# A change to a kernel

A Trainium2 kernel in Tile. Each change is traced through the code before it is run; then its result is given, and at the end why.

## The inputs

From the reference program:

~~~python
D_MODEL = 1024
BATCH = 1
SEQ = 512
DEPTH = 1
GRID_W = 64
CTX_LEN = 256
N_MIX_GROUPS = 4
D_GROUP = D_MODEL // N_MIX_GROUPS
D_MIX = N_MIX_GROUPS * D_GROUP
A_HEADS = 4
A_QK = 32
A_V = D_GROUP // A_HEADS
Q_BLOCK = 128
ROPE_BASE = 10000.0
B_HEADS = 4
B_DIM = D_GROUP // B_HEADS
WIN_R = 8
WIN_C = 16
POOL_SIZES = (2, 4, 8, 16)
POOL_CH = D_GROUP // len(POOL_SIZES)
HY_CH = D_GROUP
HY_ORDER = 2
HY_SHORT = 3
HY_BANDS = 16
HY_EMB = 1 + 2 * HY_BANDS
HY_HIDDEN = 64
HY_SIN_FREQ = 1.0
HY_MIN_DECAY = math.log(1e-2) / 1.5
HY_MAX_DECAY = math.log(1e-2) / 0.3
D_IN = 2 * A_HEADS * 2 * A_QK + A_HEADS * A_V + 3 * B_HEADS * B_DIM + D_GROUP + (HY_ORDER + 1) * HY_CH
N_EXPERTS = 16
N_EXPERT_GROUPS = 4
TOPK_GROUPS = 1
TOP_K = 2
D_EXPERT = 512
EPS = 1e-6
kernel_name = 'hybrid_diffusion_parallel_heads_moe'
F32 = jnp.float32
_drawn_inputs = setup_inputs
def setup_inputs(seed: int = 0) -> dict:
    key = jax.random.key(seed)
    ks = iter(jax.random.split(key, 40))
    def nrm(shape, s):
        return s * jax.random.normal(next(ks), shape, F32)
    return {
        'x': nrm((BATCH, SEQ, D_MODEL), 1.0),
        'c': nrm((BATCH, D_MODEL), 1.0),
        'ctx': nrm((BATCH, CTX_LEN, D_MODEL), 1.0),
        'c_ctx': nrm((D_MODEL,), 1.0),
        'norm1_g': 1.0 + nrm((DEPTH, D_MODEL), 0.1),
        'norm2_g': 1.0 + nrm((DEPTH, D_MODEL), 0.1),
        'ada_w': nrm((DEPTH, D_MODEL, 6 * D_MODEL), 0.5 * D_MODEL ** -0.5),
        'ada_b': nrm((DEPTH, 6 * D_MODEL), 0.02),
        'w_in': nrm((DEPTH, D_MODEL, D_IN), D_MODEL ** -0.5),
        'w_out': nrm((DEPTH, D_MIX, D_MODEL), D_MIX ** -0.5),
        'a_lambda': nrm((DEPTH, 4, A_QK), 0.1),
        'a_subln_g': 1.0 + nrm((DEPTH, A_V), 0.1),
        'b_rpb': nrm((DEPTH, B_HEADS, 2 * WIN_R - 1, 2 * WIN_C - 1), 0.1),
        'pool_w': nrm((DEPTH, len(POOL_SIZES), POOL_CH, POOL_CH), POOL_CH ** -0.5),
        'pool_scale': 1.0 + nrm((DEPTH, D_GROUP), 0.1),
        'hy_short_w': nrm((DEPTH, HY_SHORT, (HY_ORDER + 1) * HY_CH), 0.5),
        'hy_short_b': nrm((DEPTH, (HY_ORDER + 1) * HY_CH), 0.02),
        'hy_f_w1': nrm((DEPTH, HY_EMB, HY_HIDDEN), HY_EMB ** -0.5),
        'hy_f_b1': nrm((DEPTH, HY_HIDDEN), 0.1),
        'hy_f_w2': nrm((DEPTH, HY_HIDDEN, HY_HIDDEN), HY_HIDDEN ** -0.5),
        'hy_f_b2': nrm((DEPTH, HY_HIDDEN), 0.1),
        'hy_f_w3': nrm((DEPTH, HY_HIDDEN, HY_ORDER * 2 * HY_CH), HY_HIDDEN ** -0.5),
        'hy_f_b3': nrm((DEPTH, HY_ORDER * 2 * HY_CH), 0.1),
        'hy_skip': nrm((DEPTH, HY_ORDER, HY_CH), 0.5),
        'router_w': nrm((D_MODEL, N_EXPERTS), D_MODEL ** -0.5),
        'router_b': nrm((N_EXPERTS,), 0.01),
        'moe_w1': nrm((DEPTH, N_EXPERTS, D_MODEL, D_EXPERT), D_MODEL ** -0.5),
        'moe_w3': nrm((DEPTH, N_EXPERTS, D_MODEL, D_EXPERT), D_MODEL ** -0.5),
        'moe_w2': nrm((DEPTH, N_EXPERTS, D_EXPERT, D_MODEL), D_EXPERT ** -0.5),
        'final_g': 1.0 + nrm((D_MODEL,), 0.1),
    }
def setup_inputs(seed=0):
    import zlib
    import numpy as np
    out = dict(_drawn_inputs(seed))
    spreads = {}
    factors = {'a_lambda': 8.0, 'b_rpb': 32.416, 'a_subln_g': 3.203, 'pool_scale': 3.227}
    for name, (base, spread) in spreads.items():
        noise = np.random.default_rng([zlib.crc32(name.encode()), seed]).standard_normal(out[name].shape)
        drawn = base * np.exp(spread * noise) if base else spread * noise
        out[name] = jnp.asarray(drawn.astype(out[name].dtype))
    for name, factor in factors.items():
        out[name] = (out[name] * factor).astype(out[name].dtype)
    return out
~~~

## The kernel

This version passes the check below. Parts that the changes do not touch are left out, as marked.

~~~python
import math
from contextlib import ExitStack
import concourse.bass as bass
import concourse.tile as tile
from concourse import mybir
from concourse._compat import with_exitstack
F32 = mybir.dt.float32
F32R = mybir.dt.float32r
I32 = mybir.dt.int32
AF = mybir.ActivationFunctionType
ALU = mybir.AluOpType
AX = mybir.AxisListType
PSUM = bass.MemoryType.PSUM
DRAM = bass.MemoryType.DRAM
S = 512
CTX = 256
D = 1024
NE = 16
EPS = 1e-6
ND, ND_LO = 2, 2
NS = NE + ND
NX = 8
NSM = 8
BIG = 1.0e30
TWO_PI_INV = 1.0 / (2.0 * math.pi)
MAGIC = 12582912.0
PI_A = 6.28125
PI_B = 0.0019350051879882812
PI_C = 3.0199159819567e-07
PI_MAX = 3.1415925
C_ID, C_ROT, C_BONE, C_ONES, C_LT = 0, 128, 256, 384, 512
C_IOTA = 640
C_TOK = 768
C_BEF = 772
C_VAL = 788
C_KEY = 796
NC_A = 812
OOB = 1024.0
HALF = 0.49609375
W_WIN = (0, 8, 24, 32)
@with_exitstack
def tile_hybrid_block(ctx, tc, ins, out):
    nc = tc.nc
    V, A, G, T, SY = nc.vector, nc.scalar, nc.gpsimd, nc.tensor, nc.sync
    def open_pool(name, side=None, space=None):
        st = ExitStack()
        kw = {"space": space} if space is not None else {"reuse_waits": "tile"}
        if side is not None:
            kw["side"] = side
        return st.enter_context(tc.tile_pool(name=name, bufs=1, **kw)), st
    def classes(pool, *sizes):
        def get(shape, dt, name, bufs=None):
            n = 4 * math.prod(shape[1:])
            for size, cnt in sizes:
                if n <= size:
                    return pool.tile(shape, dt, tag=f"c{size}", name=name, bufs=cnt)
            raise ValueError(name)
        return get
    def f(ap):
        return ap.bitcast(F32)
    def split(hi, lo, src, eng=None):
        A.copy(hi, src)
        (eng or V).tensor_sub(lo, src, f(hi))
    def mm3(ps, a, b, start, stop):
        T.matmul(ps, a[0], b[0], start=start, stop=False)
        T.matmul(ps, a[0], b[1], start=False, stop=False)
        T.matmul(ps, a[1], b[0], start=False, stop=stop)
    cst, _s = open_pool("cst", "left")
    ctx.enter_context(_s)
    rawp, _s = open_pool("rawp", "left")
    ctx.enter_context(_s)
    wsp, _s = open_pool("wsp", "left")
    ctx.enter_context(_s)
    dr = ctx.enter_context(tc.tile_pool(name="dr", bufs=1, space=DRAM))
    NRAW, NWH = 2, 2
    class Weights:
        def __init__(self, srcs, ahead=2, tags=("raw",)):
            self.srcs, self.ahead, self.tags = srcs, ahead, tags
            self.raw, self.hi, self.n = {}, {}, 0
        def load(self, upto):
            for i in range(len(self.raw), min(upto, len(self.srcs))):
                tag = self.tags[i % len(self.tags)]
                pool = rawp if tag == "raw" else wsp
                t = pool.tile([128, 2048], F32, tag=tag, name="raw", bufs=2)
                SY.dma_start(t, self.srcs[i][0])
                self.raw[i] = t
        def split(self, upto):
            for i in range(len(self.hi), min(upto, len(self.srcs))):
                self.load(i + 1)
                if not self.srcs[i][1]:
                    self.hi[i] = None
                    continue
                hi = wsp.tile([128, 2048], F32R, tag="wh", name="wh", bufs=NWH)
                lo = wsp.tile([128, 2048], F32R, tag="wl", name="wl", bufs=NWH)
                split(hi, lo, self.raw[i], self.srcs[i][1])
                self.hi[i] = [hi, lo]
        def next(self):
            self.n += 1
            return self.get(self.n - 1)
        def get(self, i):
            self.load(i + 1 + self.ahead)
            self.split(i + 1)
            if self.hi[i] is None:
                return self.raw[i]
            return self.hi[i]
    def run(g):
        for _ in g:
            pass
    def weave_n(main, fill):
        for n in main:
            for _ in range(n):
                next(fill, None)
        run(fill)
    def weave_part(main, fill):
        for n in main:
            for _ in range(n):
                next(fill, None)
    def chain(*gs):
        for g in gs:
            yield from g
    ca = cst.tile([128, NC_A], F32, name="ca")
# ... lines 122 to 131 left out
    vec = cst.tile([128, ins["vec"].shape[1]], F32, name="vec")
# ... lines 133 to 138 left out
    cvec = cst.tile([128, 8, 2], F32, name="cvec")
    SY.dma_start(cvec, ins["cc"])
    w1s = cst.tile([33, 64], F32, name="w1s")
    G.dma_start(w1s, ins["hw1"])
    w2s = cst.tile([64, 66], F32, name="w2s")
    G.dma_start(w2s, ins["hw2"])
    epsb = cst.tile([128, 1], F32, name="epsb")
    V.memset(epsb, EPS)
    xd, cd = ins["x"], ins["ctx"]
    kspec = dr.tile([2, 2, 128, 4, 256], F32, name="kspec")
    qd = dr.tile([2, 256, 512], F32, name="qd")
    kd = dr.tile([2, 256, 768], F32, name="kd")
    bqd = dr.tile([128, 2, 512], F32, name="bqd")
    bkd = dr.tile([128, 2, 768], F32, name="bkd")
    bvd = dr.tile([768, 256], F32, name="bvd")
    avd = dr.tile([768, 256], F32, name="avd")
    mixd = dr.tile([4, 128, 2, 2, 512], F32, name="mixd")
    rowd = dr.tile([4, 1024], F32, name="rowd")
    xld = dr.tile([512, 1024], F32, name="xld")
    hld = dr.tile([512, 1024], F32, name="hld")
    psx, psx_s = open_pool("psx", None, PSUM)
    pst, pst_s = open_pool("pst", None, PSUM)
    def xbank(name, shape=(128, 512)):
        return psx.tile(list(shape), F32, tag="x", name=name, bufs=2)
    def jbank(name, shape=(128, 512)):
        return psx.tile(list(shape), F32, tag="j", name=name, bufs=2)
    def tbank(name, shape=(128, 512)):
        return pst.tile(list(shape), F32, tag="t", name=name, bufs=2)
# ... lines 167 to 169 left out
    hT = [[htp.tile([128, 4, 512], F32R, name=f"ht{q}{i}") for i in range(2)] for q in range(2)]
    hC = [htp.tile([128, 8, 256], F32R, name=f"hc{q}") for q in range(2)]
    dftp, dftp_s = open_pool("dftp", "left")
    t1, t1_s = open_pool("t1", "right")
    def rstd_of(dst, ssq, n):
        A.activation(dst, ssq, AF.Sqrt, scale=1.0 / n, bias=epsb)
        V.reciprocal(dst, dst)
    def load_x(src, nt):
        xs = []
        for j in range(nt):
            t = t1.tile([128, 1024], F32, tag="xin", name="xin", bufs=6)
            SY.dma_start(t, src[j * 128:(j + 1) * 128, :])
            xs.append(t)
        return xs
    def norm_x(xs):
        nt = len(xs)
        rs = t1.tile([128, nt], F32, name=f"rs{nt}")
        for j in range(nt):
            s1 = t1.tile([128, 1024], F32, tag="xsq", name="xsq", bufs=1)
            A.activation(s1, xs[j], AF.Square, accum_out=rs[:, j:j + 1])
        rstd_of(rs, rs, 1024.0)
        for j in range(nt):
            V.tensor_scalar_mul(xs[j], xs[j], rs[:, j:j + 1])
    fp, fp_s = open_pool("fp", "left")
    fw = classes(fp, (1024, 1), (2048, 6), (4096, 7), (8192, 1))
    zt = fw([33, 512], F32, "zt")
    SY.dma_start(zt, ins["zt"])
# ... lines 197 to 205 left out
    dftf = [[dftp.tile([128, 2, 4, 128], F32R, name=f"fwd{ft}{q}") for q in range(2)] for ft in range(2)]
    def sine(dst, p, bias):
        u = fw([64, 512], F32, "su")
        k = fw([64, 512], F32, "sk")
        V.tensor_scalar(u, p, bias, None, op0=ALU.add)
        V.tensor_scalar(k, u, TWO_PI_INV, MAGIC, op0=ALU.mult, op1=ALU.add)
        V.tensor_scalar(k, k, MAGIC, None, op0=ALU.subtract)
        V.scalar_tensor_tensor(u, k, -PI_A, u, op0=ALU.mult, op1=ALU.add)
        V.scalar_tensor_tensor(u, k, -PI_B, u, op0=ALU.mult, op1=ALU.add)
        V.scalar_tensor_tensor(u, k, -PI_C, u, op0=ALU.mult, op1=ALU.add)
        V.tensor_scalar(u, u, PI_MAX, -PI_MAX, op0=ALU.min, op1=ALU.max)
        A.activation(dst, u, AF.Sin)
# ... lines 218 to 225 left out
        T.matmul(p, w2s[:, 0:64], h1, start=True, stop=True)
        h2 = fw([65, 512], F32, "h2")
        V.memset(h2[64:65, :], 1.0)
        sine(h2[0:64, :], p, w2s[:, 65:66])
        yield 1
        for n in range(2):
            hh = fw([128, 4, 2, 256], F32, "hh")
            sqs = fw([128, 2, 256], F32, "sqs")
            for j in range(4):
                p = xbank("f3")
                T.matmul(p, h2[:, j * 128:(j + 1) * 128], w3s[:, n * 512:(n + 1) * 512], start=True, stop=True)
                V.tensor_tensor(hh[:, j], p.rearrange("p (a c) -> p a c", a=2),
                                dec[:, j, None, :].to_broadcast([128, 2, 256]), op=ALU.mult)
                sq = fw([128, 2, 256], F32, "sq") if j else sqs
                A.activation(sq, hh[:, j], AF.Square)
                if j:
                    V.tensor_add(sqs, sqs, sq)
                if n == 0 and j in (1, 2):
                    for q in range(2):
                        G.dma_start(dftf[j - 1][q], ins["dftf"][:, j - 1, q])
                yield j % 2
            V.memset(hh[0:1, 0, 1, :], 0.0)
            hsp = {nm: [fw([128, 4, 256], F32R, f"h{nm}{q}") for q in range(2)] for nm in "sd"}
            for nm, op in (("s", ALU.add), ("d", ALU.subtract)):
                t = fw([128, 4, 256], F32, "hsd")
                (G if nm == "s" else V).tensor_tensor(t, hh[:, :, 0, :], hh[:, :, 1, :], op=op)
                split(hsp[nm][0], hsp[nm][1], t)
            yield 1
            ss = xbank("ss", (128, 256))
            for dd in range(2):
                T.matmul(ss, ones, sqs[:, dd, :], start=(dd == 0), stop=(dd == 1))
            rn = fw([128, 256], F32, "rn")
            A.activation(rn, ss, AF.Sqrt, bias=epsb)
            V.reciprocal(rn, rn)
            V.tensor_scalar_mul(rn, rn, 1.0 / 512.0)
            for ft in range(2):
                fwd = dftf[ft]
                pk = []
                for m in range(4):
                    p = xbank("fk", (128, 256))
                    for st in range(2):
                        j = (m % 2) * 2 + st
                        mm3(p, [w[:, st, m, :] for w in fwd], [w[:, j] for w in hsp["s" if m < 2 else "d"]],
                            st == 0, st == 1)
                    if m % 2 == 0:
                        t2 = fw([128, 2, 256], F32, "fk")
                        pk.append(t2)
                    V.tensor_tensor(t2[:, m % 2], p, rn, op=ALU.mult)
                    if m == 0:
                        V.scalar_tensor_tensor(t2[:, 0], skp[:, n], 1.0 / 512.0, t2[:, 0], op0=ALU.mult, op1=ALU.add)
                    yield m % 2
                k = fw([128, 4, 256], F32, "kt")
                G.tensor_add(k[:, 0, :], pk[0][:, 0], pk[0][:, 1])
                G.tensor_add(k[:, 1, :], pk[1][:, 0], pk[1][:, 1])
                G.tensor_sub(k[:, 2, :], pk[0][:, 0], pk[0][:, 1])
                G.tensor_sub(k[:, 3, :], pk[1][:, 1], pk[1][:, 0])
                G.dma_start(kspec[n, ft], k)
    sl = cst.tile([128, 8, 2], F32, name="sl")
    A.activation(sl, cvec, AF.Silu)
    pm = pst.tile([128, 32], F32, name="pm")
    md = cst.tile([128, 16, 2], F32, name="md")
    m1 = cst.tile([128, 8, 2], F32, name="m1")
    def ada1():
        for c in range(8):
            t = W1.next().rearrange("p (k n) -> p k n", k=8)
            p = jbank("ad", (2, 256))
            for k in range(8):
                T.matmul(p, sl[:, k, :], t[:, k, :], start=(k == 0), stop=(k == 7))
            r = t1.tile([2, 256], F32, tag="adr", name="adr", bufs=1)
            A.copy(r, p)
            for m in range(2):
                mt = c * 2 + m
                T.transpose(pm[:, mt * 2:mt * 2 + 2], r[:, m * 128:(m + 1) * 128], ident[0:2, 0:2])
            yield
        V.tensor_tensor(md, pm.rearrange("p (a b) -> p a b", b=2), adab[:, :, None].to_broadcast([128, 16, 2]),
                        op=ALU.add)
        V.tensor_scalar_add(m1, md[:, 8:16, :], 1.0)
        V.tensor_tensor(m1, m1, n1g[:, :, None].to_broadcast([128, 8, 2]), op=ALU.mult)
    def modulate(xs, vi):
        nt = len(xs)
        n = nt * 128
        for k in range(8):
            p = tbank("xt")
            for j in range(nt):
                T.transpose(p[:, j * 128:(j + 1) * 128], xs[j][:, k * 128:(k + 1) * 128], ident)
            hf = t1.tile([128, 512], F32, tag="hf", name="hf", bufs=2)
            if vi == 0:
                hi, lo = hT[0][k // 4][:, k % 4, :], hT[1][k // 4][:, k % 4, :]
            else:
                hi, lo = hC[0][:, k, :], hC[1][:, k, :]
            A.activation(hi, p[:, :n], AF.Identity, scale=m1[:, k, vi:vi + 1], bias=md[:, k, vi:vi + 1])
            V.tensor_scalar(hf[:, :n], p[:, :n], m1[:, k, vi:vi + 1], md[:, k, vi:vi + 1], op0=ALU.mult, op1=ALU.add)
            (G if k % 2 else V).tensor_sub(lo, hf[:, :n], f(hi))
            yield
    norm_x(xs_l)
    weave_n(filters(), ada1())
    xs_c = load_x(cd, 2)
    W1.load(9)
    norm_x(xs_c)
    run(modulate(xs_l, 0))
    W1.split(9)
    run(modulate(xs_c, 1))
    fp_s.close()
    t1_s.close()
    pst_s.close()
    pss, pss_s = open_pool("pss", None, PSUM)
    def sbank(name, shape=(128, 512)):
        return pss.tile(list(shape), F32, tag="t", name=name, bufs=4)
    def ada_acc(get, i):
        acc = get([128, 1024], F32, "acc")
        G.memset(acc, 0.0)
        SY.dma_start(acc[0:1, :], ins["adab2"][i:i + 1, :])
        return acc
    def ada_step(t, acc, c):
        for k in range(2):
            V.scalar_tensor_tensor(acc, t[:, k * 1024:(k + 1) * 1024], sl[:, c * 2 + k, 0:1], acc, op0=ALU.mult,
                                   op1=ALU.add)
    mcol = cst.tile([128, 2, 8], F32, name="mcol")
    def ada_fin(i, acc):
        for q in range(2):
            p = jbank("mr", (1, 512))
            T.matmul(p, ones[:, 0:1], acc[:, q * 512:(q + 1) * 512], start=True, stop=True)
            V.tensor_copy(acc[0:1, q * 512:(q + 1) * 512], p)
        A.dma_start(rowd[i:i + 1, :], acc[0:1, :])
        if i in (1, 2):
            p = jbank("rcol", (128, 8))
            for k in range(8):
                T.transpose(p[:, k:k + 1], acc[0:1, k * 128:(k + 1) * 128], ident[0:1, 0:1])
            V.tensor_copy(mcol[:, i - 1], p)
    GS = (7, 8, 1, 0, 2, 4, 6, 3, 5)
    ADA_AT = {8: (0, 0), 1: (0, 2), 0: (1, 0), 2: (1, 2), 4: (2, 0), 6: (2, 2), 3: (3, 0), 5: (3, 2)}
    srcs, at = [(ins["w_in"][GS[0]], G)], {GS[0]: 0}
    for g, nx in zip(GS, GS[1:] + (None,)):
        if nx is not None:
            at[nx] = len(srcs)
            srcs.append((ins["w_in"][nx], G))
        if g in ADA_AT:
            i, c0 = ADA_AT[g]
            at["a", i, c0] = len(srcs)
            srcs += [(ins["ada2"][i, c], None) for c in range(c0, c0 + 2)]
    at["wo"] = len(srcs)
    srcs += [(ins["w_out"][half * 2 + kh], G) for kh in (1, 0) for half in range(2)]
    W2 = Weights(srcs)
    acc_of = {}
    def mid(g, get):
        k = GS.index(g) + 1
        if k < len(GS):
            W2.split(at[GS[k]] + 1)
        if g in ADA_AT:
            i, c0 = ADA_AT[g]
            if c0 == 0:
                acc_of[i] = ada_acc(get, i)
            for c in range(2):
                ada_step(W2.get(at["a", i, c0] + c), acc_of[i], c0 + c)
            if c0 == 2:
                ada_fin(i, acc_of[i])
    def proj_w(g):
        w = W1.next() if g == 9 else W2.get(at[g])
        return [t.rearrange("p (k n) -> p k n", k=8) for t in w]
    def proj_T(g, with_ctx, use, get=None):
        w = proj_w(g)
        for m in range(2):
            pl = jbank("pl")
            for k in range(8):
                mm3(pl, [t[:, k, m * 128:(m + 1) * 128] for t in w], [hT[q][k // 4][:, k % 4, :] for q in range(2)],
                    k == 0, k == 7)
                if k % 2 == 1:
                    yield
            pc = None
            if with_ctx:
                pc = jbank("pc", (128, 256))
                for k in range(8):
                    mm3(pc, [t[:, k, m * 128:(m + 1) * 128] for t in w], [hC[q][:, k, :] for q in range(2)],
                        k == 0, k == 7)
                    if k % 4 == 3:
                        yield
            if m == 0:
                if g == 9:
                    W2.split(1)
                else:
                    mid(g, get)
            use(m, pl, pc)
    def proj_N(g, use, get):
        w = proj_w(g)
        for j in range(6):
            p = jbank("pn", (128, 256))
            for k in range(8):
                a = ([hT[q][k // 4][:, k % 4, j * 128:(j + 1) * 128] for q in range(2)] if j < 4 else
                     [hC[q][:, k, (j - 4) * 128:(j - 3) * 128] for q in range(2)])
                mm3(p, a, [t[:, k, :] for t in w], k == 0, k == 7)
                if k % 4 == 3:
                    yield
            if j == 2:
                mid(g, get)
            use(j, p)
    def put_mix(get, kt_, src):
        t = get([128, 2, 512], F32R, "mx")
        split(t[:, 0], t[:, 1], src)
        SY.dma_start(mixd[kt_ // 2, :, :, kt_ % 2, :], f(t[:]))
    hp_, hp_s = open_pool("hp", "left")
    hw = classes(hp_, (2048, 4), (4096, 3), (8192, 3))
    x1T = hp_.tile([128, 4, 256], F32, name="x1T")
    x2c = hp_.tile([128, 2, 512], F32, name="x2c")
    dfti = [[hp_.tile([128, 2, 2, 256], F32R, name=f"inv{par}{q}") for q in range(2)] for par in range(2)]
    pw_, pw_s = open_pool("pw", "right")
    pw = classes(pw_, (2048, 3), (4096, 2), (6144, 1))
    vt = hw([128, 2, 4, 256], F32R, "vt")
    def short_conv(u, g, m, pl):
        hb = pw([128, 512], F32, "hb")
        A.copy(hb.rearrange("p (r c) -> p c r", r=8), pl.rearrange("p (c r) -> p c r", r=8))
        ct = g * 2 + m
        A.activation(u, hb, AF.Identity, scale=shw[:, 6 + ct:7 + ct], bias=shb[:, ct:ct + 1])
        V.scalar_tensor_tensor(u[:, 1:512], hb[:, 0:511], shw[:, ct:ct + 1], u[:, 1:512], op0=ALU.mult, op1=ALU.add)
        V.scalar_tensor_tensor(u[:, 0:511], hb[:, 1:512], shw[:, 12 + ct:13 + ct], u[:, 0:511], op0=ALU.mult,
                               op1=ALU.add)
    def tr_time(u):
        p = sbank("ut")
        uu = u.rearrange("p (s q) -> p s q", q=2)
        for j in range(4):
            T.transpose(p[:, j * 128:(j + 1) * 128], uu[:, (j % 2) * 128:(j % 2) * 128 + 128, j // 2], ident)
        return p.rearrange("p (j c) -> p j c", j=4)
    def use_v(m, pl, pc):
        u = pw([128, 512], F32, "hu")
        short_conv(u, 2, m, pl)
        p = tr_time(u)
        split(vt[:, 0, :, m * 128:(m + 1) * 128], vt[:, 1, :, m * 128:(m + 1) * 128], p)
    def use_x1(m, pl, pc):
        u = pw([128, 512], F32, "hu")
        short_conv(u, 0, m, pl)
        p = tr_time(u)
        A.copy(x1T[:, :, m * 128:(m + 1) * 128], p)
    def use_x2(m, pl, pc):
        short_conv(x2c[:, m, :], 1, m, pl)
    W2.load(1)
    run(proj_T(9, False, use_v))
    for par in range(2):
        for q in range(2):
            G.dma_start(dfti[par][q], ins["dfti"][:, par, q])
    def spectra(n, src, ys, n0, n1):
        for ft in range(2):
            fwd = dftf[ft]
            K = hw([128, 4, 256], F32, "kt")
            SY.dma_start(K, kspec[n, ft])
            bank = xbank if ft == 0 else sbank
            pe, po = bank("pe"), bank("po")
            for par, pp in ((0, pe), (1, po)):
                for cs in range(2):
                    for st in range(2):
                        mm3(pp[:, cs * 256:(cs + 1) * 256],
                            [w[:, st, cs * 2 + par, :] for w in fwd],
                            [src[:, q, par * 2 + st, :] for q in range(2)], st == 0, st == 1)
            es = hw([128, 512], F32, "es")
            A.copy(es, pe)
            uu = hw([128, 512], F32, "uu")
            vv = hw([128, 512], F32, "vv")
            V.tensor_add(uu, es, po)
            V.tensor_sub(vv, es, po)
            yield n0 if ft == 0 else n1 // 2
            a, c, b, d = (K[:, i, :] for i in range(4))
            yr = hw([128, 4, 256], F32, "yr")
            t = hw([128, 4, 256], F32, "yt")
            V.tensor_mul(yr[:, 0], uu[:, :256], a)
            G.tensor_mul(t[:, 0], uu[:, 256:], c)
            V.tensor_mul(yr[:, 1], uu[:, :256], c)
            G.tensor_mul(t[:, 1], uu[:, 256:], a)
            V.tensor_mul(yr[:, 2], vv[:, :256], b)
            G.tensor_mul(t[:, 2], vv[:, 256:], d)
            V.tensor_mul(yr[:, 3], vv[:, :256], d)
            V.tensor_mul(t[:, 3], vv[:, 256:], b)
            V.tensor_sub(yr[:, 0], yr[:, 0], t[:, 0])
            V.tensor_add(yr[:, 1:3], yr[:, 1:3], t[:, 1:3])
            V.tensor_sub(yr[:, 3], yr[:, 3], t[:, 3])
            V.tensor_add(t[:, 0], yr[:, 0], yr[:, 2])
            G.tensor_sub(t[:, 1], yr[:, 1], yr[:, 3])
            V.tensor_sub(t[:, 2], yr[:, 0], yr[:, 2])
            G.tensor_add(t[:, 3], yr[:, 1], yr[:, 3])
            y = hw([128, 2, 4, 256], F32R, "ysp")
            split(y[:, 0], y[:, 1], t)
            ys.append(y)
            if ft == 1:
                yield n1 - n1 // 2
    def hyconv():
        ys = []
        yield from spectra(0, vt, ys, 4, 8)
        zt2 = hw([128, 2, 4, 256], F32R, "zt2")
        for par in range(2):
            p = xbank("pz")
            gi = dfti[par]
            for st in range(2):
                for ft in range(2):
                    for cs in range(2):
                        mm3(p[:, st * 256:(st + 1) * 256],
                            [gi[q][:, ft, cs, st * 128:(st + 1) * 128] for q in range(2)],
                            [ys[ft][:, q, par * 2 + cs, :] for q in range(2)],
                            ft == 0 and cs == 0, ft == 1 and cs == 1)
            z = hw([128, 2, 256], F32, "zz")
            V.tensor_mul(z, p.rearrange("p (s c) -> p s c", s=2), x1T[:, par * 2:par * 2 + 2, :])
            split(zt2[:, 0, par * 2:par * 2 + 2, :], zt2[:, 1, par * 2:par * 2 + 2, :], z)
            yield 1 if par == 0 else 4
        ys = []
        yield from spectra(1, zt2, ys, 4, 8)
        for m in range(2):
            p = xbank("py")
            for par in range(2):
                for ft in range(2):
                    for cs in range(2):
                        mm3(p[:, par * 256:(par + 1) * 256],
                            [ys[ft][:, q, par * 2 + cs, m * 128:(m + 1) * 128] for q in range(2)],
                            [dfti[par][q][:, ft, cs, :] for q in range(2)],
                            ft == 0 and cs == 0, ft == 1 and cs == 1)
            o = hw([128, 512], F32, "mo")
            for par in range(2):
                V.tensor_tensor(o.rearrange("p (c q r) -> p q r c", q=2, r=8)[:, par],
                                p[:, par * 256:(par + 1) * 256].rearrange("p (r c) -> p r c", r=8),
                                x2c[:, m, :].rearrange("p (r c q) -> p q r c", r=8, q=2)[:, par], op=ALU.mult)
            put_mix(hw, 6 + m, o)
            yield 2
    lp = cst.tile([128, 2, 32], F32, name="lp")
    lr = cst.tile([128, 4], F32, name="lr")
    lv4 = lamv.rearrange("p (a b c) -> p a b c", a=2, b=2)
    V.tensor_mul(lp, lv4[:, :, 0, :], lv4[:, :, 1, :])
    V.tensor_reduce(lr[:, 0:2], lp, axis=AX.X, op=ALU.add)
    A.activation(lr[:, 0:2], lr[:, 0:2], AF.Exp)
    V.tensor_sub(lr[:, 2:3], lr[:, 1:2], lr[:, 0:1])
    V.tensor_scalar_add(lr[:, 3:4], lr[:, 2:3], -0.2)
    nlam = lr[:, 3:4]
    def use_aqk(dst, rope, scale=1.0):
        def use(m, pl, pc):
            q = pw([128, 512], F32, "aq")
            A.activation(q, pl, AF.Copy, scale=scale)
            p = sbank("rp")
            T.matmul(p, rotp, q, start=True, stop=True)
            t = pw([128, 512], F32, "at")
            V.tensor_mul(t, p, rope[:, 1, :])
            G.tensor_mul(q, q, rope[:, 0, :])
            V.tensor_add(q, q, t)
            qs = pw([128, 2, 768], F32R, "aqs")
            split(qs[:, 0, :512], qs[:, 1, :512], q)
            n = 512
            if pc is not None:
                split(qs[:, 0, 512:], qs[:, 1, 512:], pc)
                n = 768
            for i in range(2):
                SY.dma_start(dst[i, m * 128:(m + 1) * 128, :], f(qs[:, i, :n]))
        return use
    def put_v(dst, get):
        def use(j, p):
            t = get([128, 256], F32, "bvs")
            (A.copy if j % 2 else V.tensor_copy)(t, p)
            SY.dma_start(dst[j * 128:(j + 1) * 128, :], t)
        return use
    def projA():
        rope = pw([128, 2, 512], F32, "rope")
        G.dma_start(rope, ins["rope"])
        yield from proj_T(7, False, use_x1, pw)
        yield from proj_T(8, False, use_x2, pw)
        yield from proj_T(1, True, use_aqk(kd, rope), pw)
        yield from proj_T(0, False, use_aqk(qd, rope, -(32 ** -0.5)), pw)
        yield from proj_N(2, put_v(avd, pw), pw)
    weave_n(hyconv(), projA())
    hp_s.close()
    dftp_s.close()
    pw_s.close()
    pss_s.close()
    pss, pss_s = open_pool("pss3", None, PSUM)
    NRB, NR2 = 2, 2
    rb_, rb_s = open_pool("rb", "left")
    ap_, ap_s = open_pool("ap", "left")
    aw = classes(ap_, (2048, 2), (4096, 2), (6144, 6))
    pw_, pw_s = open_pool("pc", "right")
    pw = classes(pw_, (2048, 3), (2112, 3), (4096, 4), (6144, 1))
    def attnA():
        avs = aw([128, 6, 256], F32, "av")
        SY.dma_start(avs, avd.rearrange("(j p) c -> p j c", p=128))
        tiles = [(h, qt) for h in range(4) for qt in range(4)]
        qk, ss, st = {}, {}, {}
        def load(h):
            qs = aw([96, 2, 512], F32R, "qst")
            ks = aw([96, 2, 768], F32R, "kst")
            for cmp in range(2):
                r0 = h * 64 + cmp * 32
                for i, (qi, ki) in enumerate(((0, 0), (1, 0), (0, 1))):
                    SY.dma_start(f(qs[i * 32:(i + 1) * 32, cmp, :]), qd[qi, r0:r0 + 32, :])
                    SY.dma_start(f(ks[i * 32:(i + 1) * 32, cmp, :]), kd[ki, r0:r0 + 32, :])
            qk[h] = (qs, ks)
        def scores(h, qt, cmp):
            qs, ks = qk[h]
            s = pss.tile([128, 1024], F32, tag="s", name="s", bufs=2)
            q = qs[:, cmp, qt * 128:(qt + 1) * 128]
            T.matmul(s[:, 0:512], q, ks[:, cmp, 0:512], start=True, stop=True)
            T.matmul(s[:, 512:768], q, ks[:, cmp, 512:768], start=True, stop=True)
            ss[h, qt, cmp] = s
        def av(h, qp, aT):
            po = xbank("poA", (128, 256))
            for c in range(6):
                T.matmul(po, avs[:, c, (h // 2) * 128:(h // 2 + 1) * 128], aT[:, c, :], start=(c == 0), stop=(c == 5))
            rr = slice((h % 2) * 64, (h % 2) * 64 + 64)
            A.copy(st["os"][rr, qp * 256:(qp + 1) * 256], po[rr, :])
        load(0)
        scores(0, 0, 0)
        scores(0, 0, 1)
        for ti, (h, qt) in enumerate(tiles):
            if qt == 0 and h + 1 < 4:
                load(h + 1)
            if qt == 0 and h % 2 == 0:
                st["os"] = aw([128, 512], F32, "oA")
            ml = cst.tile([128, 4], F32, tag="ml", name="ml", bufs=6)
# ... lines 633 to 680 left out
    def spill_b(m, shape, name, dst):
        if m == 0:
            near[name] = rb_.tile(shape, F32R, tag="rb", name=name + "0", bufs=NRB)
            return near[name], lambda: None
        t = pw(shape, F32R, name)
        return t, lambda: A.dma_start(dst, f(t[:]))
    def use_bk(m, pl, pc):
        t, put = spill_b(m, [128, 2, 768], "bk", bkd)
        split(t[:, 0, :512], t[:, 1, :512], pl)
        split(t[:, 0, 512:], t[:, 1, 512:], pc)
        put()
    def use_bq(m, pl, pc):
        q = pw([128, 512], F32, "bq")
        A.activation(q, pl, AF.Copy, scale=-0.125)
        t, put = spill_b(m, [128, 2, 512], "bq", bqd)
        split(t[:, 0], t[:, 1], q)
        put()
    icn = pw_.tile([128, 2, 512], F32, name="icn")
    G.dma_start(icn, ins["icnt"])
    pwt = cst.tile([128, 2, 128], F32, name="pwt")
    G.dma_start(pwt, ins["poolw"])
    late = []
    def use_pool(m, pl, pc):
        PAD = 8
# ... lines 705 to 723 left out
        def fin():
            p = jbank("pp")
            T.matmul(p, pwt[:, m, :], sm, start=True, stop=True)
            o = pw([128, 512], F32, "po")
            A.activation(o.rearrange("p (c r) -> p r c", r=8), p.rearrange("p (r c) -> p r c", r=8), AF.Copy,
                         scale=psc[:, m:m + 1])
            put_mix(pw, 4 + m, o)
# ... lines 731 to 735 left out
    def projB():
        yield from proj_T(4, True, use_bk, pw)
        yield from proj_T(6, False, use_pool, pw)
        for i, _ in enumerate(proj_T(3, False, use_bq, pw)):
            if i in (2, 3):
                late.pop(0)()
            yield
        yield from proj_N(5, put_v(bvd, pw), pw)
        W2.n = at["wo"]
    def attnB():
# ... lines 746 to 749 left out
        bp_, rel["bp"] = open_pool("bp", "right")
        bw = classes(bp_, (2048, 7), (4096, 8), (6144, 1))
        tiles = [(h, qt) for h in range(4) for qt in range(4)]
        ld, sB, st = {}, {}, {}
# ... lines 754 to 767 left out
        def load_bias(h):
            bias = bw([128, 4, 256], F32, "bias")
            SY.dma_start(bias, ins["bias"][h])
            ld["b", h] = bias
        def scores(h, qt):
            bq, bk, _, _ = ld[h // 2]
            rr = slice((h % 2) * 64, (h % 2) * 64 + 64)
            p = jbank("sB")
            w0 = W_WIN[qt] * 8
            for (o0, k0) in ((0, w0), (256, 512)):
                mm3(p[:, o0:o0 + 256], [bq[rr, q, qt * 128:(qt + 1) * 128] for q in range(2)],
                    [bk[rr, q, k0:k0 + 256] for q in range(2)], True, True)
            sB[h, qt] = p
# ... lines 781 to 784 left out
        for ti, (h, qt) in enumerate(tiles):
# ... lines 786 to 795 left out
            ml = cst.tile([128, 4], F32, tag="ml", name="ml", bufs=6)
# ... lines 797 to 832 left out
    def load_mix(pool, g):
        mixt[g] = pool.tile([128, 2, 2, 512], F32R, name=f"mix{g}")
        SY.dma_start(f(mixt[g][:]), mixd[g])
# ... lines 836 to 841 left out
    wd_, wd_s = open_pool("wd", "left")
    ww = classes(wd_, (2048, 3))
    g1b = wd_.tile([128, 1024], F32, name="g1b")
    xl = [wd_.tile([128, 1024], F32, name=f"xl{j}") for j in range(4)]
    rw = wd_.tile([128, 8, 16], F32, name="rw")
    n2b = wd_.tile([128, 1024], F32, name="n2b")
    def wo_unit(w, half, j, kh):
        p = psb.tile([128, 512], F32, tag="w", name="pw", bufs=4)
        for n, k in enumerate((2, 3, 0, 1) if kh == 1 else (0, 1, 2, 3)):
            mt = mixt[kh * 2 + k // 2]
            mm3(p, [mt[:, q, k % 2, j * 128:(j + 1) * 128] for q in range(2)],
                [w[q].rearrange("p (k n) -> p k n", k=4)[:, k, :] for q in range(2)], n == 0, n == 3)
        t = ww([128, 512], F32, "mo")
        V.tensor_mul(t, p, g1b[:, half * 512:(half + 1) * 512])
        xv = xl[j][:, half * 512:(half + 1) * 512]
        (G if kh == 1 else V).tensor_add(xv, xv, t)
# ... lines 858 to 879 left out
    wp_, wp_s = open_pool("wp", "right")
    we = classes(wp_, (512, 3), (2048, 2), (4096, 6))
    def brow(i, name):
        t = we([128, 1024], F32, name)
        SY.dma_start(t, rowd[i].partition_broadcast(128))
        return t
    lg = rt_.tile([128, 4, 16], F32, name="lg")
    rs2 = rt_.tile([128, 4], F32, name="rs2")
# ... lines 888 to 892 left out
    b16 = rt_.tile([128, 16], F32, name="b16")
# ... lines 894 to 896 left out
    rw2 = rt_.tile([128, 8, 16], F32, name="rw2")
# ... lines 898 to 902 left out
    def rlogit(j, half):
        p = xbank("tH")
        for i in range(4):
            k = half * 4 + i
            T.transpose(p[:, i * 128:(i + 1) * 128], xl[j][:, k * 128:(k + 1) * 128], ident)
        ht = we([128, 4, 128], F32, "htr")
        A.copy(ht, p.rearrange("p (c q) -> p c q", q=128))
        if half == 0:
            plT[j] = jbank("plT", (16, 128))
        for i in range(4):
            k = half * 4 + i
            T.matmul(plT[j], rw2[:, k, :], ht[:, i, :], start=(k == 0), stop=(k == 7))
# ... lines 915 to 945 left out
    mo_, mo_s = open_pool("moe", "left")
    mp = classes(mo_, (2048, 6), (4096, 6))
    def small(shape, name, dt=F32):
        return rs_.tile(shape, dt, name=name)
# ... lines 950 to 969 left out
    def ranks(dst, src, n, nm):
        t = small([128, n, 4, 2, 4], "rk" + nm)
        o = src[:, :, None, :].to_broadcast([128, n, 4, 4])
        m = src[:, :, :, None].to_broadcast([128, n, 4, 4])
        V.tensor_tensor(t[:, :, :, 0, :], o, m, op=ALU.is_equal)
        V.tensor_tensor(t[:, :, :, 1, :], o, m, op=ALU.is_gt)
        V.tensor_tensor(t[:, :, :, 0, :], t[:, :, :, 0, :], bef[:, None].to_broadcast([128, n, 4, 4]), op=ALU.mult)
        V.tensor_reduce(dst, t.rearrange("p n m a b -> p (n m) (a b)"), axis=AX.X, op=ALU.add)
# ... lines 978 to 987 left out
    M = small([128, 4, 16], "r_M")
# ... lines 989 to 1036 left out
    def spread(ohp, q_, r_, msk, k4, nt):
        V.tensor_tensor(ohp[:, k4], iota[:, None, :].to_broadcast([128, 4, 128]),
                        r_[:, k4, None].to_broadcast([128, 4, 128]), op=ALU.is_equal)
        V.tensor_tensor(msk[:, k4], iota[:, None, 0:nt].to_broadcast([128, 4, nt]),
                        q_[:, k4, None].to_broadcast([128, 4, nt]), op=ALU.is_equal)
    def lookup(p, ohp, oht, msk, val, k4):
        nt, nv = msk.shape[2], val.shape[2]
        V.tensor_tensor(oht[:, k4], msk[:, k4, None, :].to_broadcast([128, 4, nv, nt]),
                        val[:, k4, :, None].to_broadcast([128, 4, nv, nt]), op=ALU.mult)
        for i in range(k4.start, k4.stop):
            T.matmul(fl(p), ohp[:, i, :], oht[:, i].rearrange("p a b -> p (a b)"), start=(i == 0), stop=(i == 7))
# ... lines 1048 to 1050 left out
    ohp = mo_.tile([128, 8, 128], F32R, name="ohp")
    oht = [mo_.tile([128, 8, i + 1, NS], F32R, name=f"oht{i}") for i in range(2)]
    msk = mo_.tile([128, 8, NS], F32, name="msk")
# ... lines 1054 to 1060 left out
    xgs = [mo_.tile([128, 1024], F32, name=f"xg{i}") for i in range(2)]
# ... lines 1062 to 1064 left out
    def gather(xg, tix, rows=128):
        G.indirect_dma_start(out=xg[0:rows], out_offset=None, in_=hld[:, :],
                             in_offset=bass.IndirectOffsetOnAxis(ap=tab["ids"][0:rows, 0, tix:tix + 1], axis=0),
                             bounds_check=511, oob_is_err=False)
# ... lines 1069 to 1115 left out
    NRC = 3
    rings = [(rb_, "rb", NRB), (rawp, "raw", NRAW), (r2_, "r2", NR2), (rc_, "rc", NRC)]
    rot = [0]
    def ring_tile(name):
        tot = sum(n for _, _, n in rings)
        i = rot[0] % tot
        rot[0] += 1
        for pool, tag, n in rings:
            if i < n:
                return pool.tile([128, 2048], F32, tag=tag, name=name, bufs=n)
            i -= n
    mw = ins["moe_w"]
    mwr = mw.rearrange("e c p n -> (e c p) n")
    g2b = mo_.tile([128, 1024], F32, name="g2b")
    SY.dma_start(g2b, rowd[3].partition_broadcast(128))
    def x_prep(xg, get, small=False):
# ... lines 1132 to 1136 left out
        for g in range(2):
            p = psm.tile([128, 4, r], F32, tag="tp", name="tpx", bufs=2)
# ... lines 1139 to 1149 left out
    def mm(st, ps, x, k, w, start, stop):
        if st["small"]:
            T.matmul(ps, x[:, k, :], w[0], start=start, stop=False)
            T.matmul(ps, x[:, k, :], w[1], start=False, stop=stop)
        else:
            mm3(ps, [t[:, k, :] for t in x], w, start, stop)
    def up(st, c, w):
        if c == 0:
            st["ph"] = psm.tile([128, 2, 512], F32, tag="h", name="h", bufs=2)
        wv = [t_.rearrange("p (k n) -> p k n", k=4) for t_ in w]
        for i in range(4):
            k = (c // 2) * 4 + i
            mm(st, st["ph"][:, c % 2, :], st["xT"], k, [v[:, i, :] for v in wv], k == 0, k == 7)
# ... lines 1163 to 1175 left out
    def act_t(st, get):
        r = 64 if st["small"] else 128
        p = psm.tile([128, 4, r], F32, tag="tp", name="tph", bufs=2)
        for i in range(4):
            T.transpose(p[:, i, :], st["hs"][:, i * 128:(i + 1) * 128], ident[0:r, 0:r])
        if st["small"]:
            hx = get([128, 4, 2, 64], F32R, "hxs")
            split(hx[:, :, 0, :], hx[:, :, 1, :], p)
            st["hx"] = hx.rearrange("p k a b -> p k (a b)")
        else:
            st["hx"] = [get([128, 4, 128], F32R, f"hx{q}") for q in range(2)]
            split(st["hx"][0], st["hx"][1], p)
    def down(st, c, w):
        if c == 4:
            st["py"] = psm.tile([128, 2, 512], F32, tag="y", name="y", bufs=1)
        wv = [t_.rearrange("p (k n) -> p k n", k=2) for t_ in w]
        for i in range(2):
            fk = (c - 4) * 2 + i
            for n in range(2):
                mm(st, st["py"][:, n, :], st["hx"], fk, [v[:, i, n * 512:(n + 1) * 512] for v in wv], fk == 0, fk == 3)
# ... lines 1196 to 1198 left out
        py = st["py"]
# ... lines 1200 to 1212 left out
    NW = 4
    AHEAD = 3
    WC = 1280
    def w_moe(i):
        i %= NW
        pool, x, n = (wsp, "", NWH) if i < 2 else (rc_, "2", NW - 2)
        return [pool.tile([128, 2048], F32R, tag=q + x, name=q, bufs=n) for q in ("wh", "wl")]
    order = [0, 1, 8, 9, 2, 10, 3, 11, 4, 12, 5, 13, 6, 14, 7, 15]
    tiles = []
# ... lines 1222 to 1225 left out
    of = lambda s: [t for t, x in enumerate(tiles) if x[0] == s]
# ... lines 1227 to 1243 left out
    def load_w(t, s, c):
        if s < 2:
            SY.dma_start(t, mw[s, c])
            return
        if s not in eids:
            eids[s] = SY.value_load(eosi[0:1, s:s + 1], min_val=0, max_val=NE - 1)
        SY.dma_start(t, mw[bass.ds(eids[s], 1), c].rearrange("e p n -> p (e n)"))
    def ensure(m):
        n = len(wq)
        while n <= m:
            s, c = chunks[n]
            t = ring_tile("mw")
            load_w(t, s, c)
            w = w_moe(n)
            A.copy(w[0], t)
            for eng, cs_ in ((V, slice(0, WC)), (G, slice(WC, 2048))):
                eng.tensor_sub(w[1][:, cs_], t[:, cs_], f(w[0][:, cs_]))
            wq[chunks[n]] = w
            n += 1
# ... lines 1263 to 1265 left out
    def prep_next():
        k = prepped[0]
        if k < len(tiles):
            sts[k]["xT"] = x_prep(xgs[k % 2], mp, tiles[k][2])
            if k + 2 < len(tiles):
                gather(xgs[k % 2], tiles[k + 2][3], rows_of(k + 2))
            prepped[0] += 1
# ... lines 1273 to 1297 left out
    fg = fi_.tile([128, 1024], F32, name="fgb")
    SY.dma_start(fg, ins["fg"].partition_broadcast(128))
    nxv = nc.values_load(nxi[0:1, 0:1], min_val=0, max_val=NX)
    with tc.If(nxv > 0):
        ov_, ov_s = open_pool("over", "left")
        ow = lambda shape, dt, name: ov_.tile(shape, dt, tag=name, name=name, bufs=1)
# ... lines 1304 to 1323 left out
        for nm, val in (("i", vid), ("g", vg)):
            o_ = ow([128, 8, val.shape[2], NX], F32R, "ox" + nm)
            p = psm.tile([128, val.shape[2], NX], F32, tag="tp", name="px" + nm, bufs=2)
# ... lines 1327 to 1356 left out
    wrm = cst.tile([128, 1], F32, name="wrm")
    A.activation(wrm, epsb, AF.Sqrt)
    xvs = []
    for j in range(4):
        xvs.append(fi_.tile([128, 1024], F32, name=f"xvf{j}"))
        SY.dma_start(xvs[j], xld[j * 128:(j + 1) * 128, :])
    for j in range(4):
        xv = xvs[j]
        r = cst.tile([128, 1], F32, tag="xr", name="xr", bufs=4)
        o = fi_.tile([128, 1024], F32, tag="o", name="o", bufs=4)
# ... lines 1367 to 1440 left out
def _layout(inp):
# ... lines 1442 to 1456 left out
    vec[:, 50] = np.tile(g["a_subln_g"][0], 2)
# ... lines 1458 to 1473 left out
    pw = np.zeros((128, 2, 128), f32)
# ... lines 1475 to 1501 left out
def kernel(**inputs):
# ... lines 1503 to 1510 left out
    for name, a in data.items():
        arrays[f"in_{name}_dram"] = a
        aps[name] = nc.dram_tensor(f"in_{name}_dram", a.shape, _mybir.dt.from_np(a.dtype), kind="ExternalInput").ap()
    o = nc.dram_tensor("out_0_dram", (S, D), _mybir.dt.from_np(_np.dtype("float32")), kind="ExternalOutput").ap()
# ... lines 1515 to 1520 left out
~~~

## The check

Each version is built for the chip and then run in the instruction-level simulator with its race detector on. The run must end, and the outputs must be finite and agree with the reference within bounds. A version can fail by a data race, a semaphore race, a deadlock, NaN or inf, wrong values, a read of memory that it has not written, or a refusal by the build. The simulator fills memory that was never written with NaN and refuses most reads of bytes that still belong to an earlier tile. Tile gives a tile its slot at its first write; tiles of one tag take their slots in the order in which the code first writes them, while other ready work may be reordered; a deadlock over slots is found when the kernel is built.

## Change 1, to the kernel above

~~~diff
--- before.py
+++ after.py
@@ -423,12 +423,12 @@
         split(t[:, 0], t[:, 1], src)
         SY.dma_start(mixd[kt_ // 2, :, :, kt_ % 2, :], f(t[:]))
     hp_, hp_s = open_pool("hp", "left")
-    hw = classes(hp_, (2048, 4), (4096, 3), (8192, 3))
+    hw = classes(hp_, (2048, 5), (4096, 2), (8192, 3))
     x1T = hp_.tile([128, 4, 256], F32, name="x1T")
     x2c = hp_.tile([128, 2, 512], F32, name="x2c")
     dfti = [[hp_.tile([128, 2, 2, 256], F32R, name=f"inv{par}{q}") for q in range(2)] for par in range(2)]
     pw_, pw_s = open_pool("pw", "right")
-    pw = classes(pw_, (2048, 3), (4096, 2), (6144, 1))
+    pw = classes(pw_, (2048, 4), (4096, 2), (6144, 1))
     vt = hw([128, 2, 4, 256], F32R, "vt")
     def short_conv(u, g, m, pl):
         hb = pw([128, 512], F32, "hb")
~~~

### Trace

1. The diff, hunk by hunk.
   - `hw = classes(hp_, (2048, 4), (4096, 3), (8192, 3))` becomes `(2048, 5), (4096, 2), (8192, 3)`. In pool `hp`, tag `c2048` goes from 4 to 5 slots and tag `c4096` from 3 to 2.
   - `pw = classes(pw_, (2048, 3), (4096, 2), (6144, 1))` becomes `(2048, 4), ...`. In pool `pw` on the right side, tag `c2048` goes from 3 to 4 slots.
   - No PSUM bank, shape, index or DMA changes.

2. Space. Pool `hp` changes by +2048 and −4096 bytes per partition, a net of −2048. Pool `pw` grows by 2048. Both are open during `weave_n(hyconv(), projA())`, so the joint total is unchanged and the build has no new reason to run out of SBUF.

3. Membership of `hw`'s classes. `get` takes `n = 4 * math.prod(shape[1:])` and the first class with `n <= size`.
   - `kt`, `yr` and `yt` are `[128, 4, 256]`, so 4096 bytes, class `c4096`.
   - `mx` in `put_mix(hw, ...)` is `[128, 2, 512]`, also 4096.
   - `es`, `uu`, `vv`, `mo` and `zz` are 2048 bytes.
   - `vt`, `ysp` and `zt2` are 8192 bytes.
   - `x1T`, `x2c` and `dfti` come straight from `hp_` under other tags.

4. Do the extra `c2048` slots harm anything? A larger ring only delays reuse. `es`, `uu` and `vv` of one pass take three slots, and a fourth and fifth let the next pass start sooner. In `pw`, `rope` is `[128, 2, 512]`, 4096 bytes, so it stays outside the enlarged class, while `hb`, `hu`, `aq` and `at` gain one slot. Reads and writes inside a tile keep their tracked dependencies, so nothing is lost there.

5. First trip through `c4096`: `spectra(0, vt, ys, 4, 8)`, `ft = 0`. First writes in code order:
   - `SY.dma_start(K, kspec[n, ft])` gives K slot 0.
   - `V.tensor_mul(yr[:, 0], uu[:, :256], a)` gives yr slot 1.
   - `G.tensor_mul(t[:, 0], uu[:, 256:], c)` is the first write of `t`, the third tile of the tag, and only two slots exist.

   Nothing else took a slot earlier: the one `hw` tile before this is `vt`, which is 8192 bytes.

6. Can slot 0 be free by then? `a, c, b, d = (K[:, i, :] for i in range(4))` are views of K. The instruction that needs the slot, `G.tensor_mul(t[:, 0], uu[:, 256:], c)`, itself reads `K[:, 1, :]`. K's release depends on all its accessors, this one included, and also on `V.tensor_mul(t[:, 3], vv[:, 256:], b)`, which writes `t` later. The write of `t` would wait for K's release and K's release for that write: a cycle.

7. Can slot 1 be free instead? `yr` is read afterwards by `V.tensor_sub(yr[:, 0], yr[:, 0], t[:, 0])`, which needs `t[:, 0]` itself, and by `V.tensor_add(t[:, 0], yr[:, 0], yr[:, 2])`. Its release also lies behind `t`, which makes a second cycle.

8. Could reordering help? All of `yr`'s accessors up to the final sums depend on `t`'s data, so no order of ready work ends either lifetime. Tiles of one tag are first written in code order, so `t` cannot go before K or yr either. Even if it could, three tiles are needed together at the product stage: K as input, yr and t as outputs. Three live tiles against two slots fail in every order.

9. Does the old count agree? With three slots, K, yr and t fill 0, 1 and 2. At `ft = 1` the next K takes slot 0, released once the four products on each side are done. The next yr waits for the old yr's last reads, the sums into `t`, and the next t for its `split`. Three is exactly the minimum, which matches the passing code.

10. Middle and last trips. `ft = 1`, and `spectra(1, zt2, ys, 4, 8)` with both `ft`, have the same triple, so each would block alike. The two final `mx` tiles need one slot at a time and would fit in two. The omitted parts (for instance `filters`, `attnA`) do not allocate from `hw`, which is only live between its `open_pool` and `hp_s.close()`; those lines are printed.

11. Weighing. The extra slots in the two `c2048` rings are harmless and space is neutral. The cut of `c4096` to two leaves the first write of `yt` waiting on K or yr, both of which can only end after that write. This holds on every schedule and should be met while the kernel is being built, before any value is computed. The forecast is a slot deadlock.

Verdict before the run: it deadlocks (chance of passing: 2 in 100).

### Result

The version deadlocked.

~~~text
DeadlockException: Deadlock detected!
Tile yt_885 (needed by I-887, InstTensorTensor from kernel.py::488) is waiting for a slot of tag 'c4096' of pool 'hp' (bufs=2); all of that tag's slots are held by kt_819, yr_884.
Tile pl_1408 (needed by I-1409, InstMatmult from kernel.py::65) is waiting for a slot of tag 'j' of pool 'psx' (bufs=2); all of that tag's slots are held by pc_1368, pl_1323.
Tile wh_1646 (needed by I-1648, InstTensorCopy from kernel.py::62) is waiting for a slot of tag 'wh' (without tag= or offset=, a tile's tag is its name) of pool 'wsp' (bufs=2); all of that tag's slots are held by wh_1287, wh_1497.
Tile raw_1656 (needed by I-1657, InstDMACopy from kernel.py::85) is waiting for a slot of tag 'raw' (without tag= or offset=, a tile's tag is its name) of pool 'rawp' (bufs=2); all of that tag's slots are held by raw_1506, raw_1652.
If the tiles on a line above must be live at the same time, raise bufs= for their tag or give some of them another tag.
  line 1515, in kernel: with _tile.TileContext(nc) as tc:
~~~

## Trying a fix

Steps 5 to 8 found this: `yt_885` is the third tile of `c4096` in `hp` (bufs=2), behind `kt_819` and `yr_884`. The `pl_1408`, `wh_1646` and `raw_1656` lines name other rings. A third 4096-byte slot would end the neutral space total, so `yt` becomes two 2048-byte tiles in the ring of five.

~~~diff
--- before.py
+++ after.py
@@ -484,22 +484,25 @@
             a, c, b, d = (K[:, i, :] for i in range(4))
             yr = hw([128, 4, 256], F32, "yr")
-            t = hw([128, 4, 256], F32, "yt")
+            th = [hw([128, 2, 256], F32, f"yt{i}") for i in range(2)]
+            t = [th[i // 2][:, i % 2] for i in range(4)]
             V.tensor_mul(yr[:, 0], uu[:, :256], a)
-            G.tensor_mul(t[:, 0], uu[:, 256:], c)
+            G.tensor_mul(t[0], uu[:, 256:], c)
             V.tensor_mul(yr[:, 1], uu[:, :256], c)
-            G.tensor_mul(t[:, 1], uu[:, 256:], a)
+            G.tensor_mul(t[1], uu[:, 256:], a)
             V.tensor_mul(yr[:, 2], vv[:, :256], b)
-            G.tensor_mul(t[:, 2], vv[:, 256:], d)
+            G.tensor_mul(t[2], vv[:, 256:], d)
             V.tensor_mul(yr[:, 3], vv[:, :256], d)
-            V.tensor_mul(t[:, 3], vv[:, 256:], b)
-            V.tensor_sub(yr[:, 0], yr[:, 0], t[:, 0])
-            V.tensor_add(yr[:, 1:3], yr[:, 1:3], t[:, 1:3])
-            V.tensor_sub(yr[:, 3], yr[:, 3], t[:, 3])
-            V.tensor_add(t[:, 0], yr[:, 0], yr[:, 2])
-            G.tensor_sub(t[:, 1], yr[:, 1], yr[:, 3])
-            V.tensor_sub(t[:, 2], yr[:, 0], yr[:, 2])
-            G.tensor_add(t[:, 3], yr[:, 1], yr[:, 3])
+            V.tensor_mul(t[3], vv[:, 256:], b)
+            V.tensor_sub(yr[:, 0], yr[:, 0], t[0])
+            V.tensor_add(yr[:, 1], yr[:, 1], t[1])
+            V.tensor_add(yr[:, 2], yr[:, 2], t[2])
+            V.tensor_sub(yr[:, 3], yr[:, 3], t[3])
+            V.tensor_add(t[0], yr[:, 0], yr[:, 2])
+            G.tensor_sub(t[1], yr[:, 1], yr[:, 3])
+            V.tensor_sub(t[2], yr[:, 0], yr[:, 2])
+            G.tensor_add(t[3], yr[:, 1], yr[:, 3])
             y = hw([128, 2, 4, 256], F32R, "ysp")
-            split(y[:, 0], y[:, 1], t)
+            for i in range(2):
+                split(y[:, 0, i * 2:i * 2 + 2], y[:, 1, i * 2:i * 2 + 2], th[i])
             ys.append(y)
             if ft == 1:
~~~

Class `c4096` then holds only `kt` and `yr` within a pass, and `c2048` holds `es`, `uu`, `vv` and the two halves: five tiles against five slots, with `es` dead before the halves are written. Later tiles `zz` and `mo` wait only on finished passes. Pool sizes stay as in the change, so space stays neutral. The arithmetic is the same per element. The remaining risk is a slip in the split slices or in the new order of waits, which seems small. Chance of passing: 91 in 100.

The patched version passed the check.

The run confirms that five `c2048` and two `c4096` slots in `hp` suffice once `yt` is two halves; the patched version was not run on a chip. This cures the fault and keeps every slot count of the change. The halves take up the slot that the change added to `c2048` of `hp` and the one that was spare beside `es`, `uu` and `vv` before.

The forecast's "`es` dead before the halves are written" holds for the order in which slots are given, since `V.tensor_sub(vv, es, po)` reads `es` last and is the first write of `vv` in the same tag. It does not hold for the engines as they run: `G.tensor_mul(t[0], uu[:, 256:], c)` takes no data from that subtraction and need not wait for it. With five slots the two tiles need not share one. Another place is `hw`'s class line, with `(4096, 3)`: with the five `c2048` slots kept, it would take 4096 bytes per partition more than the change does.

## Why change 1 failed

The rule is in the stated check: a tile gets its slot at its first write, tiles of one tag are first written in code order, and a cycle of waits over slots is found when the kernel is built. Tiles that must be live together therefore need as many slots of their tag. Before the change, the third `c4096` slot protected these lines.

On a chip. The build stops while the instructions are being ordered, so no program exists and nothing reaches a chip.

The trace in hindsight. Steps 5 to 7 decided it and hold. One sentence of step 8 is too wide: the products written into `yr`, such as `V.tensor_mul(yr[:, 1], uu[:, :256], c)`, access `yr` and need nothing from `t`. Its conclusion stands, because the subtractions, the additions and the sums that end `yr`'s life do need `t`.

Recounted: step 2's −2048 for `hp` (+2048 − 4096) and +2048 for `pw` give an unchanged joint total, and the patched version keeps it. Step 9's minimum of three holds while `t` is one 4096-byte tile; as two 2048-byte tiles it leaves two tiles of a pass in `c4096` and puts five in `c2048`. Step 4's gain, a next pass that can start sooner on spare slots, is what the halves take up in `hp`. The passing run bears out its view that the larger rings, the fourth `c2048` slot of `pw` included, do no harm.

The later message lines were not traced; they are likely consequences, since `projA` is woven with `hyconv`, and they are absent from the passing run. No step rested on left-out lines: everything from the opening of `hp` to `hp_s.close()` is printed.

To carry over. When slots are moved from one size class of a pool to another, list by byte size the tiles that fall in the reduced class and count those live at once, an instruction's input and first-written output included. A total that still fits says nothing about that count.
